# A change to a kernel

A Trainium2 kernel in raw Bass. Each change is traced through the code before it is run; then its result is given, and at the end why.

## The inputs

From the reference program:

~~~python
D_MODEL = 1024
BATCH = 1
SEQ = 1024
DEPTH = 2
N_A = max(1, DEPTH // 2)
N_B = DEPTH - N_A
D_CONV = D_MODEL
CONV_K = 3
N_HEADS = 16
HEAD_DIM = D_MODEL // N_HEADS
D_ATTN = N_HEADS * HEAD_DIM
Q_BLOCK = 128
EPS = 1e-6
DEPTH_2 = 1
HEAD_DIM_2 = 64
SWA_HEADS = 8
SWA_KV_HEADS = 2
SWA_GROUP = SWA_HEADS // SWA_KV_HEADS
WINDOW = 128
DIFF_HEADS = 4
DIFF_VDIM = 2 * HEAD_DIM_2
BLOCK = 128
D_FF = 2816
CONV_WIDTH = 3
RMS_EPS = 1e-6
NEG_INF = -1e30
SWA_Q = SWA_HEADS * HEAD_DIM_2
SWA_KV = SWA_KV_HEADS * HEAD_DIM_2
DIFF_QK = DIFF_HEADS * 2 * HEAD_DIM_2
DIFF_V = DIFF_HEADS * DIFF_VDIM
IN_COLS = SWA_Q + 2 * SWA_KV + 2 * DIFF_QK + DIFF_V + 2 * D_MODEL
_drawn_inputs = setup_inputs
def setup_inputs(seed=0):
    out = dict(first_inputs(seed))
    for name, value in second_inputs(seed + 1).items():
        if name != "x":
            out[name + "_2"] = value
    return out
def setup_inputs(seed=0):
    import zlib
    import numpy as np
    out = dict(_drawn_inputs(seed))
    spreads = {}
    factors = {'a_mod_b': 3.803,
     'a_norm_g': 3.612,
     'kv_mod_b': 8.0,
     'kv_norm_g': 8.0,
     'b_mod_b': 8.0,
     'b_norm_g': 8.0,
     'final_norm_g': 2.803,
     'norm1_g_2': 8.0,
     'swa_sinks_2': 200.0,
     'diff_subln_g_2': 45.981,
     'norm2_g_2': 8.0,
     'conv_b_2': 25.121,
     'final_g_2': 22.742}
    for name, (base, spread) in spreads.items():
        noise = np.random.default_rng([zlib.crc32(name.encode()), seed]).standard_normal(out[name].shape)
        drawn = base * np.exp(spread * noise) if base else spread * noise
        out[name] = __import__('jax').numpy.asarray(drawn.astype(out[name].dtype))
    for name, factor in factors.items():
        out[name] = (out[name] * factor).astype(out[name].dtype)
    return out
~~~

## The kernel

This version passes the check below. Parts that the changes do not touch are left out, as marked.

~~~python
from contextlib import ExitStack
import numpy as np
import concourse.bass as bass
from concourse import mybir
F32 = mybir.dt.float32
F32R = mybir.dt.float32r
ALU = mybir.AluOpType
ACT = mybir.ActivationFunctionType
AX_X = mybir.AxisListType.X
P = 128
T = 1024
D = 1024
# ... lines 13 to 24 left out
FC = D_FF // P
# ... lines 26 to 67 left out
U_IN2 = U_BOUT + 2 * KC
U_BRANCH = U_IN2 + 34
U_OUT2 = U_BRANCH + KC
U_FFN = U_OUT2 + 2 * KC
# ... lines 72 to 86 left out
SEVENS = {U_IN2: 15, U_FFN: FC - 2}
LAST_IN2 = SEVENS[U_IN2] - 1
# ... lines 89 to 94 left out
QK = 4
SUM_AT = 4
P1, P2, P6, P5, P7, P4, P3 = range(7)
# ... lines 98 to 184 left out
        before = [used[b] for b in takes if used[b] is not None]
# ... lines 186 to 192 left out
def program(nc, a, out, known):
    names = {}
    ctx = ExitStack()
    with ctx:
# ... lines 197 to 204 left out
        def at(name, offset, shape, dt=F32):
            return nc.alloc_sbuf_tensor_at(name, [P] + shape, dt, offset=offset)
# ... lines 207 to 302 left out
        def hn_of(n, x):
            if n in ("n1", "n2"):
                hf, j = divmod(x, KC)
                return opBf[:, 0, j, HALF:T] if hf else opBf[:, j // QK, j % QK, 0:HALF]
            return hn[:, x % 2, :]
        def seven_raw(i, row, k_half):
            w = (w_raw, w_odd)[i % 2]
            return w[:, row, QK * k_half:QK * (k_half + 1), :].rearrange("p k n -> p (k n)")
        def seven_sum(which):
            return X[:, {P5: 0, P6: 1, P7: 4, P3: 5}[which], HALF:T]
        def seven_source(i, which):
            if which in (P1, P2, P4):
                return seven_raw(i, which == P4, which != P1)
            return seven_sum(which)
        def seven_weight(q, i, which, part):
            if which < 2:
                return w_first[:, which, part, :]
            if which == P3:
                return Xr[:, 2 + part, HALF:T]
            if which == P7 and q == U_IN2 and i == LAST_IN2:
                return Xr[:, part, HALF:T]
            return Xr[:, {P6: 0, P5: 4, P7: 6, P4: 2}[which] + part, 0:HALF]
        def token_sum(which, c):
            return opBf[:, {P5: 0, P7: 0, P6: 0, P4: 1}[which], (QK if which == P6 else 0) + c,
                        slice(0, HALF) if which in (P5, P4) else slice(HALF, T)]
        def token_part(which, part, c):
            lower, upper = slice(0, HALF), slice(HALF, T)
            if which == P1:
                return opA[:, part, c, lower]
            if which in (P2, P3):
                return opA[:, part, QK + c, lower if which == P2 else upper]
            if part:
                return opB[:, {P5: 0, P7: 0, P6: 0, P4: 1}[which], (QK if which == P6 else 0) + c,
                           lower if which in (P5, P4) else upper]
            return {P6: opB[:, 1, c, upper], P5: opB[:, 1, QK + c, upper],
                    P7: opA[:, 0, c, upper], P4: opA[:, 1, c, upper]}[which]
        def seven_bank(i, which):
            return (0 if i % 2 else 4) + {P1: 0, P6: 0, P7: 0, P2: 1, P5: 2, P3: 2, P4: 3}[which]
# ... lines 341 to 349 left out
        def in2_stage(row, part):
            return opB[:, part, QK + 2 * row:QK + 2 * row + 2, 0:HALF]
        def in2_plain(row):
            return opBf[:, 0, QK + 2 * row:QK + 2 * row + 2, 0:HALF]
# ... lines 354 to 357 left out
        def z_part(f, part, hf):
            return opB[:, part, QK + 2 * (f % 2) + hf, 0:HALF]
# ... lines 360 to 372 left out
        pe_done, act_done, dve_done, pool_done = sem("pe_done"), sem("act_done"), sem("dve_done"), sem("pool_done")
# ... lines 374 to 405 left out
        def at(*name):
            return known.get(name, 0)
# ... lines 408 to 441 left out
        def second_loads(sp):
# ... lines 443 to 448 left out
            def diff_keys(q):
                j, m = diff_map(q)
                slot = key_slot(q)
                if q == 1:
                    sp.wait_ge(pe_done, at("seven", U_IN2, LAST_IN2, P3))
# ... lines 454 to 461 left out
            def swa_keys_values(g):
                if g:
                    sp.wait_ge(pe_done, at("seven", U_IN2, LAST_IN2, P3))
# ... lines 465 to 495 left out
            sp.wait_ge(pe_done, at("seven", U_IN2, LAST_IN2, P1))
# ... lines 497 to 499 left out
            sp.wait_ge(pe_done, at("seven", U_IN2, LAST_IN2, P7))
            sp.wait_ge(dve_done, at("seven_w", U_IN2, LAST_IN2, P3))
            query_half(0, 0, 1)
            swa_keys_values(0)
            sp.wait_ge(pe_done, at("seven", U_IN2, LAST_IN2, P4))
# ... lines 505 to 508 left out
            sp.wait_ge(pe_done, at("seven", U_IN2, LAST_IN2, P3))
# ... lines 510 to 891 left out
        def second_dve(dve):
            def swa_probs(x):
# ... lines 894 to 899 left out
                else:
                    dve.wait_ge(pool_done, at("seven_sum", U_IN2, LAST_IN2, P3))
# ... lines 902 to 1011 left out
        def _(sp):
# ... lines 1013 to 1111 left out
            def reload_half_spilled(q, j):
                for hf in range(2):
                    sp.wait_ge(x_half[hf], at("x_half", q, hf))
                if q == U_FFN:
                    sp.wait_ge(pe_done, at("seven", q, SEVENS[q] - 1, P3))
# ... lines 1117 to 1130 left out
            def seven_load(q, i):
# ... lines 1132 to 1136 left out
                else:
                    sp.wait_ge(dve_done, at("seven_w", q, i - 2, P4 if i > 2 else P2))
                    sp.wait_ge(pool_done, at("seven_sum", q, i - 2, P3))
# ... lines 1140 to 1143 left out
            def z_load(hf, g, k):
                f = FGROUPS[g][0] + k
                sp.wait_ge(z_stored[f % 2], at("z_stored", f))
                if (hf, g) == (0, 0):
                    sp.wait_ge(pe_done, at("seven", U_FFN, SEVENS[U_FFN] - 1, P1 if k < QK else P2))
# ... lines 1149 to 1152 left out
                else:
                    sp.wait_ge(pe_done, at("seven", U_FFN, SEVENS[U_FFN] - 1, P3))
# ... lines 1155 to 1171 left out
            for u in range(2, len(UNITS)):
# ... lines 1173 to 1184 left out
                if u == U_IN2 + 4:
                    spill_half(U_IN2, 1)
                    spill_rstd()
                    for i in range(SEVENS[U_IN2]):
# ... lines 1189 to 1208 left out
                if u == U_DOWN:
                    spill_half(U_FFN, 1)
                    for i in range(SEVENS[U_FFN]):
                        seven_load(U_FFN, i)
                    sp.wait_ge(dve_done, at("seven_w", U_FFN, SEVENS[U_FFN] - 2, P4))
                    sp.wait_ge(pool_done, at("seven_sum", U_FFN, SEVENS[U_FFN] - 2, P3))
# ... lines 1215 to 1248 left out
        def _(pool):
# ... lines 1250 to 1270 left out
            def split(u):
# ... lines 1272 to 1277 left out
                if u in (U_DOWN, U_DOWN + 1):
                    pool.wait_ge(pe_done, at("seven", U_FFN, SEVENS[U_FFN] - 1, (P1, P2)[u - U_DOWN]))
                    pool.wait_ge(dve_done, at("seven_w", U_FFN, SEVENS[U_FFN] - 1, P4))
# ... lines 1281 to 1346 left out
            def second_pool():
                far = -MASKED * 512
                for hf in range(2):
                    w = bias[:, hf, :].rearrange("p (b k) -> p b k", b=NQ)
                    pool.wait_ge(pe_done, at("seven", U_IN2, LAST_IN2 - 1, P7))
# ... lines 1352 to 1367 left out
                for g in range(2):
                    if g:
                        pool.wait_ge(pe_done, at("seven", U_IN2, LAST_IN2, P3))
                    else:
                        pool.wait_ge(pe_done, at("seven", U_IN2, LAST_IN2, P5))
                        pool.wait_ge(dve_done, at("seven_w", U_IN2, LAST_IN2, P3))
# ... lines 1374 to 1401 left out
                                       diff_diag[:, NQ * (h % 2):NQ * (h % 2) + NQ, :], ALU.add).then_inc(pool_done, 1)
                    step(pool_done, "sec_sq_eps", h)
                def low(h):
                    j, hf = divmod(h, 2)
                    t = slice(hf * HALF, (hf + 1) * HALF)
                    pool.wait_ge(act_done, at("sec_ohi", h))
                    pool.wait_ge(pool_done, now(pool_done))
                    pool.tensor_tensor(opA[:, 1, 4 + j, t], half_tile(h)[:, 1, :], opA[:, 0, 4 + j, t].bitcast(F32),
                                       ALU.subtract).then_inc(pool_done, 1)
                    step(pool_done, "sec_out", h)
                def branch_split(n):
                    u = U_BRANCH + n
                    pool.wait_ge(w_in[u % 2], at("w_in", u))
                    pool.wait_ge(pool_done, now(pool_done))
                    pool.tensor_copy(branch_part(n, 0), branch_raw(n)).then_inc(pool_done, 1)
                    step(pool_done)
                    pool.wait_ge(pool_done, now(pool_done))
                    pool.tensor_tensor(branch_part(n, 1), branch_raw(n), branch_part(n, 0).bitcast(F32), ALU.subtract).then_inc(pool_done, 1)
                    step(pool_done, "split", u)
                pool.wait_ge(dve_done, at("sec_p", SWA_STEPS - 1, 0))
                for t in range(SWA_STEPS, SECOND_STEPS):
                    if t in (SWA_STEPS + NT + 1, SWA_STEPS + 2 * NT + 1):
                        branch_split((t - SWA_STEPS) // NT - 1)
                    if SWA_STEPS <= t - 1 < STEPS:
                        own_scale(t - 1)
                    if squared_at(t) is not None:
                        square_eps(squared_at(t))
                    if half_at(t, RMS_LAG + 1) is not None:
# ... lines 1430 to 1435 stand in the diff
                    pool.wait_ge(seven_in[i % 2], at("seven_in", q, i))
                    if i:
                        pool.wait_ge(dve_done, at("seven_w", q, i - 1, which))
                    else:
                        pool.wait_ge(x_half[1], at("x_half", q, 1))
                        pool.wait_ge(dve_done, at("xn", NORM_OF[q], 2 * KC - 1))
                    pool.wait_ge(pool_done, now(pool_done))
                    pool.tensor_tensor(seven_sum(which), in0, in1, op).then_inc(pool_done, 1)
                    step(pool_done, "seven_sum", q, i, which)
            for u in range(len(UNITS)):
                if u == U_BOUT:
                    stick_consts()
                for q in SEVENS:
                    if u == q + 4:
                        for i in range(SEVENS[q]):
                            weight_sums(q, i)
                if u == U_BRANCH:
                    second_pool()
                if u not in SPLIT_BY_DVE and u not in NO_UNIT and u not in AHEAD:
                    split(u)
                if u == U_BOUT + 1:
                    stick_pool()
        @block.tensor
        def _(pe):
            def product(ps, hi_w, lo_w, rhs, chunks, k0, name, ready=None, hf=0, norms=()):
                for k in range(chunks):
                    if k == SUM_AT:
                        for n in norms:
# ... lines 1464 to 1532 left out
            def sevens(q, i):
                def products(which, start, stop):
                    pe.wait_ge(dve_done, at("seven_w", q, i, which))
                    if i == 0 and which in (P5, P6, P7, P4):
                        pe.wait_ge(dve_done, at("token_lo", q, which, QK - 1))
                    for c in range(QK):
                        for n, (w, part) in enumerate(((0, 0), (1, 0), (0, 1))):
                            ins = pe.matmul(PS[:, seven_bank(i, which), :], seven_weight(q, i, which, w)[:, c * P:(c + 1) * P],
                                            token_part(which, part, c), start=(start and c == 0 and n == 0),
                                            stop=(stop and c == QK - 1 and n == 2), skip_group_check=True)
# ... lines 1543 to 1550 left out
                elif i < 2:
                    pe.wait_ge(act_done, at("in2_copy", in2_unit(i - 2, 0)))
                else:
                    pe.wait_ge(act_done, at("snap", q, i - 2, 2))
                    pe.wait_ge(dve_done, at("block", q, i - 2, 0, 0))
                values_out(0)
                products(P1, True, False)
                products(P2, True, True)
                pe.wait_ge(act_done, at("snap", q, i, 0))
                products(P6, False, False)
                if i < 2 and q == U_FFN:
                    pe.wait_ge(dve_done, at("fz", i, 1))
                elif i < 2:
                    pe.wait_ge(act_done, at("in2_copy", in2_unit(i - 2, 1)))
# ... lines 1565 to 1568 left out
                products(P5, True, False)
# ... lines 1570 to 1573 left out
                pe.wait_ge(act_done, at("snap", q, i, 1))
                products(P7, False, True)
                products(P4, True, True)
                pe.wait_ge(dve_done, at("block", q, i, 1, 1))
                products(P3, False, True)
            def turn_block(i, row):
                u, first = in2_unit(i, row), seven_bank(i, P1) + 2 * row
# ... lines 1581 to 1586 left out
            def down(hf, g, n):
# ... lines 1588 to 1590 left out
                if hf == 0 and g == 0:
                    pe.wait_ge(dve_done, at("fz", FC - 2, 1) if n < 4 else at("block", U_FFN, SEVENS[U_FFN] - 1, 0, 1))
# ... lines 1593 to 1706 left out
            for i in range(SEVENS[U_IN2]):
# ... lines 1708 to 1724 left out
            for i in range(SEVENS[U_FFN]):
# ... lines 1726 to 1742 left out
        def _(act):
# ... lines 1744 to 1912 left out
            def weight_high(q, i, which):
                if i >= SEVENS[q]:
                    return
                if which in (P1, P2, P4):
                    act.wait_ge(seven_in[i % 2], at("seven_in", q, i))
                else:
                    act.wait_ge(pool_done, at("seven_sum", q, i, which))
                if i:
                    act.wait_ge(pe_done, at("seven", q, i - 1, which))
                elif which < 2:
                    act.wait_ge(pe_done, at("unit", q + 3, 1))
                else:
                    act.wait_ge(x_half[which == P3], at("x_half", q, int(which == P3)))
                    act.wait_ge(dve_done, at("xn", NORM_OF[q], 2 * KC - 1))
                if (q, i, which) == (U_IN2, LAST_IN2, P7):
                    act.wait_ge(dve_done, at("seven_w", q, i, P5))
                    act.wait_ge(pool_done, at("seven_sum", q, i, P3))
                act.wait_ge(act_done, now(act_done))
                act.activation(seven_weight(q, i, which, 0), seven_source(i, which), ACT.Copy).then_inc(act_done, 1)
                step(act_done, "seven_hi", q, i, which)
            def token_high(q, which, c):
                act.wait_ge(dve_done, at("token_sum", q, which, c))
                if which in (P7, P4):
                    act.wait_ge(pe_done, at("unit", q + 1, 1))
                act.wait_ge(act_done, now(act_done))
                act.activation(token_part(which, 0, c), token_sum(which, c), ACT.Copy).then_inc(act_done, 1)
                step(act_done, "token_hi", q, which, c)
            def snap(q, i, n):
                act.wait_ge(pe_done, at("seven", q, i, (P1, P6, P7)[n]))
                if n < 2 and i:
                    act.wait_ge(dve_done, at("block", q, i - 1, 0, n))
                elif n == 2 and q == U_FFN and i:
                    act.wait_ge(dve_done, at("fz", i + 1, 0))
                elif n == 2 and q == U_IN2:
                    u = in2_unit(i - 2, 1)
                    if in2_kind(u) == "value":
                        act.wait_ge(pe_done, at("v_T", u))
                    elif in2_kind(u) == "parts":
                        act.wait_ge(dve_done, at("in2_lo", u))
                if q == U_IN2 and i == 0:
                    act.wait_ge(rstd_out, at("rstd_out"))
                act.wait_ge(act_done, now(act_done))
                act.activation(block_tile(q, i, 1)[:, 0:HALF] if n == 2 else M[1][:, n * HALF:(n + 1) * HALF],
                               PS[:, seven_bank(i, P1), :], ACT.Copy).then_inc(act_done, 1)
                step(act_done, "snap", q, i, n)
            def in2_copy(i, row):
                u = in2_unit(i, row)
                act.wait_ge(pe_done, at("unit", u, 1))
                act.wait_ge(dve_done, at("lo", "n1", 2 * KC - 1))
                act.wait_ge(act_done, now(act_done))
                act.activation(block_tile(U_IN2, i, row)[:], banks(bank(u, 0)), ACT.Copy).then_inc(act_done, 1)
                step(act_done, "in2_copy", u)
            def in2_use(i, row):
                u, tile = in2_unit(i, row), block_tile(U_IN2, i, row)
                kind = in2_kind(u)
                if i >= 0 and kind != "value":
                    act.wait_ge(dve_done, at("block", U_IN2, i, row, 0))
                    act.wait_ge(dve_done, at("block", U_IN2, i, row, 1))
                if i > -2:
                    act.wait_ge(in2_stored[row], at("in2_stored", in2_unit(i - 1, row)))
                else:
                    act.wait_ge(pe_done, at("unit", U_IN2 + 1, 1))
                act.wait_ge(act_done, now(act_done))
                if kind == "value":
                    act.wait_ge(pe_done, at("v_T", u))
                    first = seven_bank(i, P1) + 2 * row
                    act.activation(in2_plain(row), PS[:, first:first + 2, :], ACT.Copy).then_inc(act_done, 1)
                    step(act_done, "in2_used", u)
                elif kind == "gate":
                    act.activation(in2_plain(row), halves_of(tile[:]), ACT.Sigmoid).then_inc(act_done, 1)
                    step(act_done, "in2_used", u)
                else:
                    act.activation(in2_stage(row, 0), halves_of(tile[:]), ACT.Copy, scale=in2_scale(in2_place(u))).then_inc(act_done, 1)
                    step(act_done, "in2_used", u)
            def in2_store(i, row):
                u = in2_unit(i, row)
                n = in2_place(u)
                act.wait_ge(act_done, at("in2_used", u))
                if in2_kind(u) == "parts":
                    act.wait_ge(dve_done, at("in2_lo", u))
                    dram, row0 = (q2_dram, n * P) if n < 8 else (k2_dram, (n - 8) * P)
                    for part in range(2):
                        act.dma_start(halves_of(dram[part, row0:row0 + P, :]), in2_stage(row, part).bitcast(F32)).then_inc(in2_stored[row], 16)
                        step(in2_stored[row], "in2_stored", u, by=16)
                elif in2_kind(u) == "value":
                    dst = va_dram if n == 13 else vd_dram[n - 14]
                    act.dma_start(halves_of(dst), in2_plain(row)).then_inc(in2_stored[row], 16)
                    step(in2_stored[row], "in2_stored", u, by=16)
                else:
                    act.dma_start(halves_of(gate_dram[n - 18]), in2_plain(row)).then_inc(in2_stored[row], 16)
                    step(in2_stored[row], "in2_stored", u, by=16)
            def in2_act():
                q = U_IN2
                weight_high(q, 0, P4)
                token_high(q, P5, 0)
                token_high(q, P6, 0)
                weight_high(q, 0, P6)
                weight_high(q, 0, P5)
                token_high(q, P5, 1)
# ... lines 2012 to 2024 stand in the diff
                for c in range(QK):
                    token_high(q, P4, c)
# ... lines 2027 to 2048 stand in the diff
                    weight_high(q, i, P3)
                    if not turned[0]:
                        in2_use(i - 1, 0)
                    weight_high(q, i + 1, P2)
                    if not turned[1]:
                        in2_use(i - 1, 1)
                    snap(q, i, 1)
                    weight_high(q, i + 1, P6)
                    weight_high(q, i + 1, P5)
                    for row in range(2):
                        if turned[row]:
                            in2_use(i - 1, row)
                    in2_store(i - 1, 0)
                    snap(q, i, 2)
                    in2_store(i - 1, 1)
                    weight_high(q, i + 1, P7)
                    weight_high(q, i + 1, P4)
                for row in range(2):
                    in2_use(SEVENS[q] - 1, row)
                    in2_store(SEVENS[q] - 1, row)
            def act_hl(u, former, scale):
                act.wait_ge(pe_done, at("unit", u, 1))
                if former is not None:
                    act.wait_ge(stored[former % 2], at("stored", former))
                act.wait_ge(act_done, now(act_done))
                act.activation(stage[:, u % 2, 0, :], banks(bank(u, 0)), ACT.Copy, scale=scale).then_inc(act_done, 1)
                step(act_done, "hl_hi", u)
            def store_hl(u, dram, row0):
# ... lines 2077 to 2122 left out
            def gelu(f, hf):
                act.wait_ge(dve_done, at("fconv", f, hf))
                act.wait_ge(act_done, now(act_done))
                act.activation(yt[:, hf, :], yt[:, hf, :], ACT.Gelu).then_inc(act_done, 1)
                step(act_done, "fg", f, hf)
            def z_high(f, hf):
                act.wait_ge(dve_done, at("fz", f, hf))
                if f >= 2:
                    act.wait_ge(z_stored[f % 2], at("z_stored", f - 2))
                else:
                    act.wait_ge(pe_done, at("unit", U_FFN + 1, 1))
                act.wait_ge(act_done, now(act_done))
                act.activation(z_part(f, 0, hf), yt[:, hf, :], ACT.Copy).then_inc(act_done, 1)
                step(act_done, "fh", f, hf)
            def z_store(f):
                act.wait_ge(dve_done, at("fl", f, 1))
                act.wait_ge(act_done, at("fh", f, 1))
                for part in range(2):
                    src = opB[:, part, QK + 2 * (f % 2):QK + 2 * (f % 2) + 2, 0:HALF].bitcast(F32)
                    act.dma_start(z_dram[f, part].rearrange("p (h t) -> p h t", h=2), src).then_inc(z_stored[f % 2], 16)
                    step(z_stored[f % 2], "z_stored", f, by=16)
            def first_tap(f, hf):
                if f >= 2:
                    act.wait_ge(dve_done, at("block", U_FFN, f - 2, 0, hf))
                if f:
                    act.wait_ge(dve_done, at("fl", f - 1, hf))
                act.wait_ge(act_done, now(act_done))
                w, b = C["conv_w_2"] + 2 * FC + f, C["conv_b_2"] + f
                act.activation(yt[:, hf, :], M[0][:, hf * HALF:(hf + 1) * HALF], ACT.Identity, bias=cols[:, b:b + 1],
                               scale=cols[:, w:w + 1]).then_inc(act_done, 1)
                step(act_done, "ft", f, hf)
            q = U_FFN
            weight_high(q, 0, P4)
            token_high(q, P5, 0)
            token_high(q, P6, 0)
            weight_high(q, 0, P6)
            weight_high(q, 0, P5)
            token_high(q, P5, 1)
            token_high(q, P6, 1)
            weight_high(q, 0, P7)
            weight_high(q, 0, P3)
            for c in (2, 3):
                token_high(q, P5, c)
                token_high(q, P6, c)
            weight_high(q, 0, P1)
            weight_high(q, 0, P2)
            first_copies(*CLASSIC[0])
            for hf in range(2):
                first_tap(0, hf)
            for hf in range(2):
                gelu(0, hf)
            for c in range(QK):
                token_high(q, P7, c)
            snap(q, 0, 0)
            for c in range(QK):
                token_high(q, P4, c)
            first_copies(*CLASSIC[1])
            snap(q, 0, 1)
            for hf in range(2):
# ... lines 2182 to 2205 stand in the diff
                weight_high(q, i, P3)
                gelu(f - 1, 1)
                z_high(f - 1, 1)
                weight_high(q, i + 1, P2)
                first_tap(f, 0)
                z_store(f - 1)
                snap(q, i, 1)
                weight_high(q, i + 1, P6)
                gelu(f, 0)
                weight_high(q, i + 1, P5)
                snap(q, i, 2)
                weight_high(q, i + 1, P7)
                weight_high(q, i + 1, P4)
                z_high(f, 0)
                first_tap(f, 1)
            gelu(FC - 1, 1)
            z_high(FC - 1, 1)
            z_store(FC - 1)
            def column_rstd(hf):
                r = small[:, RS + NQ * hf:RS + NQ * hf + NQ]
                act.wait_ge(pe_done, at("norm_sum", "fin2", hf))
                act.wait_ge(act_done, now(act_done))
                act.activation(r, PS[:, 2 * hf, 0:NQ], ACT.Ln, bias=small[:, EPS_COL:EPS_COL + 1],
                               scale=1.0 / D).then_inc(act_done, 1)
                step(act_done)
                act.wait_ge(act_done, now(act_done))
                act.activation(r, r, ACT.Exp, scale=-0.5).then_inc(act_done, 1)
                step(act_done, "rstd", "fin2", hf)
# ... lines 2234 to 2242 left out
        def _(dve):
# ... lines 2244 to 2542 left out
            def weight_low(q, i, which):
                if i >= SEVENS[q]:
                    return
                dve.wait_ge(act_done, at("seven_hi", q, i, which))
                dve.wait_ge(dve_done, now(dve_done))
                dve.tensor_tensor(seven_weight(q, i, which, 1), seven_source(i, which), seven_weight(q, i, which, 0).bitcast(F32),
                                  ALU.subtract).then_inc(dve_done, 1)
                step(dve_done, "seven_w", q, i, which)
            def token_low(q, which, c):
# ... lines 2552 to 2555 left out
                step(dve_done, "token_lo", q, which, c)
            def token_sums(q, c):
                b11, b12 = hn_of(NORM_OF[q], c), hn_of(NORM_OF[q], KC + c)
                b21, b22 = hn_of(NORM_OF[q], QK + c), hn_of(NORM_OF[q], KC + QK + c)
                for which, out_of, in0, in1 in ((P5, b11, b12, b11), (P7, b12, b22, b12), (P6, b22, b22, b11),
                                                (P4, b21, b21, b22)):
# ... lines 2562 to 2564 left out
            def block_sum(q, i, row, hf):
                which, n = {(0, 0): (P2, 0), (0, 1): (P3, 1), (1, 0): (P4, 2), (1, 1): (P5, 2)}[row, hf]
                dve.wait_ge(pe_done, at("seven", q, i, which))
                dve.wait_ge(act_done, at("snap", q, i, n))
                if q == U_IN2:
                    u = in2_unit(i - 2, row)
                    if in2_kind(u) == "value":
                        dve.wait_ge(pe_done, at("v_T", u))
                    else:
                        dve.wait_ge(act_done, at("in2_used", u))
                tile = block_tile(q, i, row)
                former = block_tile(q, i, 1)[:, 0:HALF] if n == 2 else M[1][:, n * HALF:(n + 1) * HALF]
                dve.wait_ge(dve_done, now(dve_done))
                dve.tensor_tensor(tile[:, hf * HALF:(hf + 1) * HALF], former, PS[:, seven_bank(i, which), :],
                                  ALU.add).then_inc(dve_done, 1)
                step(dve_done, "block", q, i, row, hf)
            def in2_low(i, row):
                u, tile = in2_unit(i, row), block_tile(U_IN2, i, row)
                if in2_kind(u) != "parts":
                    return
                dve.wait_ge(act_done, at("in2_used", u))
                dve.wait_ge(dve_done, now(dve_done))
                dve.scalar_tensor_tensor(out=in2_stage(row, 1), in0=halves_of(tile[:]), scalar=in2_scale(in2_place(u)),
                                         in1=in2_stage(row, 0).bitcast(F32), op0=ALU.mult, op1=ALU.subtract).then_inc(dve_done, 1)
                step(dve_done, "in2_lo", u)
            def in2_dve():
                q = U_IN2
                token_sums(q, 0)
                weight_low(q, 0, P4)
                token_sums(q, 1)
                weight_low(q, 0, P6)
                weight_low(q, 0, P5)
                token_sums(q, 2)
                weight_low(q, 0, P7)
                weight_low(q, 0, P3)
                token_sums(q, 3)
                weight_low(q, 0, P1)
                weight_low(q, 0, P2)
# ... lines 2603 to 2627 stand in the diff
                    block_sum(q, i, 0, 1)
            def scale_x(n, gname, j, hf):
                t = slice(hf * HALF, (hf + 1) * HALF)
                c = C[gname] + j
                dve.wait_ge(rstd_in, at("rstd_in"))
                dve.wait_ge(x_back[j], at("x_back", 1, j))
                dve.wait_ge(dve_done, now(dve_done))
                dve.scalar_tensor_tensor(out=X[:, j, t], in0=X[:, j, t], scalar=cols[:, c:c + 1],
                                         in1=M[1][:, t], op0=ALU.mult, op1=ALU.mult).then_inc(dve_done, 1)
                step(dve_done, "x_" + n, j, hf)
            dve.wait_ge(pool_done, at("q_scales"))
            in2_dve()
            second_dve(dve)
            dve.wait_ge(gates_in, at("gates_in"))
            for n in range(KC):
                u = U_BRANCH + n
                s = u % 2
                if n == KC - 3:
                    dve.wait_ge(gates_late, at("gates_late"))
                for hf in range(2):
                    t = slice(hf * HALF, (hf + 1) * HALF)
                    dve.wait_ge(pe_done, at("unit", u, 1))
                    if n:
                        dve.wait_ge(act_done, at("mh", n - 1, hf))
                    dve.wait_ge(dve_done, now(dve_done))
                    dve.tensor_tensor(d_o[:, hf, :], gates[:, n, t], PS[:, 2 * s + hf, :], ALU.mult).then_inc(dve_done, 1)
                    step(dve_done)
                    dve.wait_ge(pe_done, at("sec_pv", STEPS - 1, second_pieces(STEPS - 1) - 1))
# ... lines 2656 to 2686 left out
            def z_low(f, hf):
                dve.wait_ge(act_done, at("fh", f, hf))
                dve.wait_ge(dve_done, now(dve_done))
                dve.tensor_tensor(z_part(f, 1, hf), yt[:, hf, :], z_part(f, 0, hf).bitcast(F32), ALU.subtract).then_inc(dve_done, 1)
                step(dve_done, "fl", f, hf)
            def other_taps(f, hf):
                t0 = hf * HALF
                dve.wait_ge(act_done, at("ft", f, hf))
                for tap, back in ((1, 1), (0, 2)):
                    lo = max(0, back - t0)
                    w = C["conv_w_2"] + tap * FC + f
                    dve.wait_ge(dve_done, now(dve_done))
                    dve.scalar_tensor_tensor(out=yt[:, hf, lo:], in0=M[0][:, t0 + lo - back:t0 + HALF - back],
                                             scalar=cols[:, w:w + 1], in1=yt[:, hf, lo:], op0=ALU.mult,
                                             op1=ALU.add).then_inc(dve_done, 1)
                    step(dve_done, "fconv", f, hf)
            def gated(f, hf):
                dve.wait_ge(act_done, at("fg", f, hf))
                dve.wait_ge(dve_done, now(dve_done))
                dve.tensor_tensor(yt[:, hf, :], yt[:, hf, :], M[3][:, hf * HALF:(hf + 1) * HALF], ALU.mult).then_inc(dve_done, 1)
                step(dve_done, "fz", f, hf)
            q = U_FFN
            token_sums(q, 0)
            weight_low(q, 0, P4)
            token_sums(q, 1)
            weight_low(q, 0, P6)
            weight_low(q, 0, P5)
            token_sums(q, 2)
            weight_low(q, 0, P7)
            weight_low(q, 0, P3)
            token_sums(q, 3)
            weight_low(q, 0, P1)
            weight_low(q, 0, P2)
            for hf in range(2):
                other_taps(0, hf)
            for c in range(QK):
                token_low(q, P6, c)
            for c in range(QK):
                token_low(q, P5, c)
            first_product(*CLASSIC[0])
            for c in range(QK):
                token_low(q, P7, c)
            for c in range(QK):
# ... lines 2730 to 2761 stand in the diff
                weight_low(q, i + 1, P4)
                z_low(f, 0)
                block_sum(q, i, 0, 1)
            other_taps(FC - 1, 1)
            gated(FC - 1, 1)
            z_low(FC - 1, 1)
            def row_out(tb):
                c = RS + tb
                row = M[ROW_PLACES[tb % 4]]
                dve.wait_ge(act_done, at("rstd", "fin2", tb // NQ))
                dve.wait_ge(pe_done, at("row_T", tb))
                dve.wait_ge(g_in, at("g_in"))
                if tb >= 4:
                    dve.wait_ge(row_gone[tb % 4], at("row_gone", tb - 4))
                dve.wait_ge(dve_done, now(dve_done))
                dve.scalar_tensor_tensor(out=row[:].rearrange("p (e d) -> p e d", e=2),
                                         in0=PS[:, row_bank(tb):row_bank(tb) + 2, :], scalar=small[:, c:c + 1],
                                         in1=g_rows[:, :, HALF:T], op0=ALU.mult, op1=ALU.mult).then_inc(dve_done, 1)
                step(dve_done, "row_out", tb)
            for j in range(KC):
                residual("fin2", down_unit(0, 2, j), GATE2, j, 0, 2)
                if j:
                    sq_add("fin2", j - 1, 0)
            sq_add("fin2", KC - 1, 0)
            for j in range(KC):
                residual("fin2", down_unit(1, 2, j), GATE2, j, 1, 2)
                if j:
                    sq_add("fin2", j - 1, 1)
# ... lines 2790 to 2807 left out
~~~

## The check

Each version is built for the chip and then run in the instruction-level simulator with its race detector on. The run must end, and the outputs must be finite and agree with the reference within bounds. A version can fail by a data race, a semaphore race, a deadlock, NaN or inf, wrong values, a read of memory that it has not written, or a refusal by the build. The simulator fills memory that was never written with NaN and refuses most reads of bytes that still belong to an earlier tile.

## Change 1, to the kernel above

~~~diff
--- before.py
+++ after.py
@@ -1430,6 +1430,8 @@
                         low(half_at(t, RMS_LAG + 1))
                 pool.wait_ge(pe_done, at("sec_T", last_piece(STEPS - 2)))
             def weight_sums(q, i):
+                if (q, i) == (U_IN2, 1):
+                    pool.wait_ge(dve_done, at("token_lo", q, P4, QK - 1))
                 a11, a12, a21, a22 = (seven_raw(i, r, k) for r in range(2) for k in range(2))
                 for which, in0, in1, op in ((P5, a21, a22, ALU.add), (P6, seven_sum(P5), a11, ALU.subtract),
                                             (P7, a11, a21, ALU.subtract), (P3, a12, seven_sum(P6), ALU.subtract)):
@@ -2012,13 +2014,14 @@
                 token_high(q, P6, 1)
                 weight_high(q, 0, P7)
                 weight_high(q, 0, P3)
-                for c in (2, 3):
-                    token_high(q, P5, c)
-                    token_high(q, P6, c)
+                token_high(q, P5, 2)
+                token_high(q, P6, 2)
+                for row in range(2):
+                    in2_copy(-2, row)
                 weight_high(q, 0, P1)
                 weight_high(q, 0, P2)
-                for row in range(2):
-                    in2_copy(-2, row)
+                token_high(q, P5, 3)
+                token_high(q, P6, 3)
                 for c in range(QK):
                     token_high(q, P7, c)
                 snap(q, 0, 0)
@@ -2027,22 +2030,36 @@
                 for row in range(2):
                     in2_copy(-1, row)
                 snap(q, 0, 1)
-                for row in range(2):
+                for row in (1, 0):
                     in2_use(-2, row)
                 weight_high(q, 1, P1)
                 weight_high(q, 1, P2)
-                for row in range(2):
+                snap(q, 0, 2)
+                for row in (1, 0):
                     in2_store(-2, row)
-                snap(q, 0, 2)
                 weight_high(q, 1, P6)
                 weight_high(q, 1, P5)
+                snap(q, 1, 0)
+                weight_high(q, 1, P7)
+                weight_high(q, 1, P4)
+                weight_high(q, 2, P1)
                 for row in range(2):
                     in2_use(-1, row)
-                weight_high(q, 1, P7)
-                weight_high(q, 1, P4)
+                snap(q, 1, 1)
+                weight_high(q, 1, P3)
+                weight_high(q, 2, P2)
                 for row in range(2):
                     in2_store(-1, row)
-                for i in range(1, SEVENS[q]):
+                weight_high(q, 2, P6)
+                in2_use(0, 0)
+                weight_high(q, 2, P5)
+                snap(q, 1, 2)
+                in2_use(0, 1)
+                for row in range(2):
+                    in2_store(0, row)
+                weight_high(q, 2, P7)
+                weight_high(q, 2, P4)
+                for i in range(2, SEVENS[q]):
                     turned = [in2_kind(in2_unit(i - 1, row)) == "value" for row in range(2)]
                     snap(q, i, 0)
                     weight_high(q, i + 1, P1)
@@ -2182,24 +2199,41 @@
                 z_high(0, hf)
             weight_high(q, 1, P1)
             weight_high(q, 1, P2)
+            weight_high(q, 1, P6)
+            weight_high(q, 1, P5)
+            snap(q, 0, 2)
             for hf in range(2):
                 first_tap(1, hf)
+            weight_high(q, 1, P7)
+            weight_high(q, 1, P4)
             z_store(0)
-            snap(q, 0, 2)
-            weight_high(q, 1, P6)
-            weight_high(q, 1, P5)
             for hf in range(2):
                 gelu(1, hf)
+            snap(q, 1, 0)
             for hf in range(2):
                 z_high(1, hf)
             first_tap(2, 0)
-            weight_high(q, 1, P7)
-            weight_high(q, 1, P4)
+            weight_high(q, 1, P3)
+            weight_high(q, 2, P1)
+            snap(q, 1, 1)
+            gelu(2, 0)
+            first_tap(2, 1)
             z_store(1)
-            gelu(2, 0)
             z_high(2, 0)
-            first_tap(2, 1)
-            for i in range(1, SEVENS[q]):
+            gelu(2, 1)
+            weight_high(q, 2, P2)
+            snap(q, 1, 2)
+            z_high(2, 1)
+            weight_high(q, 2, P6)
+            weight_high(q, 2, P5)
+            first_tap(3, 0)
+            weight_high(q, 2, P7)
+            weight_high(q, 2, P4)
+            z_store(2)
+            gelu(3, 0)
+            z_high(3, 0)
+            first_tap(3, 1)
+            for i in range(2, SEVENS[q]):
                 f = i + 2
                 snap(q, i, 0)
                 weight_high(q, i + 1, P1)
@@ -2603,25 +2637,43 @@
                 for which in (P6, P5, P7, P4):
                     for c in range(QK):
                         token_low(q, which, c)
-                for row in range(2):
-                    in2_low(-2, row)
+                in2_low(-2, 1)
+                weight_low(q, 1, P1)
                 block_sum(q, 0, 1, 1)
+                in2_low(-2, 0)
+                weight_low(q, 1, P2)
                 block_sum(q, 0, 0, 0)
-                for which in (P1, P2, P6, P5):
-                    weight_low(q, 1, which)
+                weight_low(q, 1, P6)
+                weight_low(q, 1, P5)
+                block_sum(q, 0, 1, 0)
+                block_sum(q, 0, 0, 1)
+                weight_low(q, 1, P7)
+                weight_low(q, 1, P4)
                 for row in range(2):
                     in2_low(-1, row)
-                for i in range(SEVENS[q]):
-                    if i:
-                        weight_low(q, i + 1, P1)
-                        weight_low(q, i, P3)
-                        block_sum(q, i, 0, 0)
-                        in2_low(i - 1, 0)
-                        weight_low(q, i + 1, P2)
-                        in2_low(i - 1, 1)
-                        weight_low(q, i + 1, P6)
-                        weight_low(q, i + 1, P5)
-                        block_sum(q, i, 1, 1)
+                weight_low(q, 2, P1)
+                block_sum(q, 1, 0, 0)
+                weight_low(q, 1, P3)
+                weight_low(q, 2, P2)
+                weight_low(q, 2, P6)
+                in2_low(0, 0)
+                weight_low(q, 2, P5)
+                block_sum(q, 1, 1, 1)
+                in2_low(0, 1)
+                block_sum(q, 1, 1, 0)
+                weight_low(q, 2, P7)
+                weight_low(q, 2, P4)
+                block_sum(q, 1, 0, 1)
+                for i in range(2, SEVENS[q]):
+                    weight_low(q, i + 1, P1)
+                    weight_low(q, i, P3)
+                    block_sum(q, i, 0, 0)
+                    in2_low(i - 1, 0)
+                    weight_low(q, i + 1, P2)
+                    in2_low(i - 1, 1)
+                    weight_low(q, i + 1, P6)
+                    weight_low(q, i + 1, P5)
+                    block_sum(q, i, 1, 1)
                     weight_low(q, i + 1, P7)
                     block_sum(q, i, 1, 0)
                     weight_low(q, i + 1, P4)
@@ -2730,32 +2782,54 @@
                 token_low(q, P4, c)
             for hf in range(2):
                 z_low(0, hf)
+            block_sum(q, 0, 1, 1)
+            other_taps(1, 0)
             weight_low(q, 1, P1)
-            block_sum(q, 0, 1, 1)
-            for hf in range(2):
-                other_taps(1, hf)
+            other_taps(1, 1)
+            weight_low(q, 1, P2)
             block_sum(q, 0, 0, 0)
-            weight_low(q, 1, P2)
             first_product(*CLASSIC[1])
             weight_low(q, 1, P6)
             weight_low(q, 1, P5)
-            for hf in range(2):
-                z_low(1, hf)
+            block_sum(q, 0, 0, 1)
+            z_low(1, 0)
+            block_sum(q, 0, 1, 0)
+            weight_low(q, 1, P7)
+            z_low(1, 1)
             other_taps(2, 0)
-            for i in range(SEVENS[q]):
+            weight_low(q, 1, P4)
+            gated(2, 0)
+            other_taps(2, 1)
+            weight_low(q, 1, P3)
+            z_low(2, 0)
+            gated(2, 1)
+            block_sum(q, 1, 1, 1)
+            weight_low(q, 2, P1)
+            block_sum(q, 1, 0, 0)
+            z_low(2, 1)
+            weight_low(q, 2, P2)
+            block_sum(q, 1, 1, 0)
+            other_taps(3, 0)
+            weight_low(q, 2, P6)
+            weight_low(q, 2, P5)
+            block_sum(q, 1, 0, 1)
+            weight_low(q, 2, P7)
+            gated(3, 0)
+            weight_low(q, 2, P4)
+            z_low(3, 0)
+            for i in range(2, SEVENS[q]):
                 f = i + 2
-                if i:
-                    other_taps(f - 1, 1)
-                    weight_low(q, i + 1, P1)
-                    weight_low(q, i, P3)
-                    gated(f - 1, 1)
-                    block_sum(q, i, 0, 0)
-                    z_low(f - 1, 1)
-                    weight_low(q, i + 1, P2)
-                    other_taps(f, 0)
-                    weight_low(q, i + 1, P6)
-                    weight_low(q, i + 1, P5)
-                    block_sum(q, i, 1, 1)
+                other_taps(f - 1, 1)
+                weight_low(q, i + 1, P1)
+                weight_low(q, i, P3)
+                gated(f - 1, 1)
+                block_sum(q, i, 0, 0)
+                z_low(f - 1, 1)
+                weight_low(q, i + 1, P2)
+                other_taps(f, 0)
+                weight_low(q, i + 1, P6)
+                weight_low(q, i + 1, P5)
+                block_sum(q, i, 1, 1)
                 weight_low(q, i + 1, P7)
                 block_sum(q, i, 1, 0)
                 gated(f, 0)
~~~

### Trace

1. Hunks in order.
   - Pool, `weight_sums`: one added wait on `dve_done` at `(U_IN2, 1)`.
   - ACT, `in2_act` start: `in2_copy(-2, row)` moves before `weight_high(q, 0, P1)`, and the c=3 `token_high` calls move after P2. Touches block tiles, `w_first` and opB.
   - ACT, `in2_act` trips 0 and 1: snaps, uses, stores and weights are reordered, i=1 is unrolled, and the loop starts at 2.
   - ACT, FFN: the same unrolling for i=1, touching M[1], `yt`, `z_part` and the row 1 tile.
   - DVE, `in2_dve` and FFN: `block_sum`, `weight_low`, `in2_low`, `other_taps`, `gated` and `z_low` are reordered, with i=0 and 1 unrolled.

2. Call sets: is anything dropped or doubled?
   - IN2 ACT i=1 has snap 0, 1, 2; P3 of 1; P1, P2, P6, P5, P7, P4 of 2; and use and store of 0.
   - IN2 DVE i=0 has blocks (1,1), (0,0), (1,0), (0,1). i=1 has (0,0), (1,1), (1,0), (0,1). All low weights of 1 and 2 are present.
   - FFN ACT has taps 1, 2 and 3, `gelu` up to (3,0), `z_high` up to (3,0) and `z_store` 0 to 2. The loop at i=2 continues with `gelu(3, 1)`.
   - FFN DVE ends with `z_low(3, 0)`, and the loop begins with `other_taps(3, 1)`. The sets are complete.

3. Pool wait: can `token_lo(P4, 3)` depend on `weight_sums(q, 1)`? DVE reaches it after the low weights of trip 0 and all `token_low`. ACT reaches `token_high(P4, c)` before any `weight_high(q, 1, …)`. Trip 0 sums are already issued. No cycle.

4. IN2 start. `in2_copy(-2, row)` waits on `unit` and on `lo n1`, both of which it names itself, and it was already ahead of `snap(0, 0)`. `token_high(P5, 3)` waits on `token_sum`. DVE runs `token_sums(q, 3)` before `weight_low(q, 0, P1)`, so neither direction blocks. Writing opB[1,7,upper] and opB[1,3,upper] later cannot hit the c=3 sum inputs, which lie in [0,3], [1,3,lower] and [0,7,upper].

5. IN2 trip 0. ACT runs use(-2,1), use(-2,0), P1 and P2 of 1, then `snap(q, 0, 2)`. The snap overwrites `block_tile(q, 0, 1)[:, 0:HALF]`. Was the old unit's tile read? ACT's own use precedes it, and the snap waits on `at("in2_lo", u)` for a parts unit. DVE does `in2_low(-2, 1)` first, then `weight_low(q, 1, P1)`, then `block_sum(q, 0, 1, 1)`, which needs that snap. No mutual wait arises, because `in2_low(-2, 0)` is needed only by `in2_store(-2, 0)`, after the snap. Block (0,0) follows `in2_low(-2, 0)` on DVE, under `dve.wait_ge(dve_done, now(dve_done))`.

6. PE's P3 of trip 0 waits on block (1,1), which DVE now does early. Block (0,1) waits on P3. Between them DVE needs highs P2, P6 and P5 of 1. P2 precedes snap(0,2) on ACT, while P6 and P5 follow the stores. These need PE only through P6 and P5 of trip 0. Progress holds.

7. IN2 trip 1. `snap(q, 1, 0)` needs seven(1,P1), whose bank wait is `in2_copy`, and block (0,0,0); both are earlier. `in2_use(-1, row)` waits on the store of -2, which is issued. `snap(q, 1, 1)` needs block (0,0,1) and PE P6; low P6 of 1 is before that block on DVE. `in2_store(-1, row)` needs `in2_low(-1, row)`, which comes after lows P7 and P4 of 1, whose highs are ahead on ACT.

8. `in2_use(0, 0)` needs blocks (0,0,0) and (0,0,1) plus the store of (-1,0); all are earlier. DVE's `in2_low(0, 0)` precedes low P5 of 2, and ACT gives the use before that high. `snap(q, 1, 2)` guards the old unit (-1,1), used and lowered before. DVE block (1,1,1) takes the snap, then `in2_low(0, 1)` takes the use after it. The orders match. If a trip 0 unit is a value, the use waits on `v_T`; the PE turning lines are left out, but both uses still follow `snap(q, 1, 1)`. Staging reuse is closed by `in2_stored[row]`, one semaphore per row, so swapping rows mixes no increments.

9. FFN trip 0. `snap(q, 0, 2)` has no `fz` wait at i=0. Could the earlier place overwrite something `first_product(*CLASSIC[1])` needs? The earlier order already had this snap ahead of `gelu(1, hf)`, and that product's `fz(1)` feeds later ACT work, so both orders place the write first. What it newly passes is `first_tap(1, hf)`, a reader of M[0] with output `yt`, and not a reader of the tile at column 0 that `gated` takes from M[3].

10. M[0]: `block_sum(q, 0, 0, 0)` comes after both `other_taps(1, …)`, the second of which reads columns 510 upward. Both wait on `ft`, so ACT has read too. For f=2, `other_taps(2, 1)` precedes `block_sum(q, 1, 0, 0)`. `other_taps(3, 0)` reads M[0][0:511] at most, before `block_sum(q, 1, 0, 1)` writes columns 512 upward. Disjoint.

11. M[3]: is `snap(q, 1, 2)` safe against `gated(2, 0)`? It waits on `at("fz", i + 1, 0)`, which is fz(2,0). `block_sum(q, 0, 1, 0)` precedes `gated(2, 0)`. `block_sum(q, 1, 1, 1)` writes the upper half after `gated(2, 1)`. M[1] halves are guarded by block (0,0,n) in `snap`.

12. FFN deadlock walk.
    - DVE at `block_sum(q, 0, 0, 1)` needs PE P3, released by (1,1).
    - `z_low(1, 0)` needs z_high(1,0), after snap(1,0), which needs PE P1 of 1 and block (0,0,0); those are met.
    - `other_taps(2, 0)` needs first_tap(2,0), which waits on fl(1,0), just done.
    - `gated(2, 0)` needs gelu(2,0), after snap(1,1). PE P6 of 1 needs low P6, already done.
    - `z_low(2, 0)` needs z_high(2,0), after z_store(1), which waits on fl(1,1), done.
    - `gated(2, 1)` needs gelu(2,1), next on ACT; then snap(1,2) and z_high(2,1) in turn.
    - `gated(3, 0)` needs gelu(3,0), after highs P7 and P4 of 2 and `z_store(2)`, whose fl(2,1) precedes. No loop.

13. Bank reuse: FFN DVE now does block (0,0,1) before (0,1,0), while the general order is the reverse. PE lines near P5 and P7 are left out. Could trip 2 write bank 7 before (0,1,0) reads it? `products(P1, …)` of trip 2 waits on `seven_w(q, 2, P1)`. That low weight is issued after `block_sum(q, 0, 1, 0)`, and each DVE step waits on the whole counter. So every bank read of trip 0 is complete. IN2 has the same property, with `weight_low(q, 2, P1)` after all four blocks, and for trip 3 `weight_low(q, 3, P1)` follows the blocks of trip 1.

14. Raw weights: `seven_load` for i=2 waits on seven_w(0,P2), still the last of trip 0; for i=3 it waits on seven_w(1,P4). Raw reads of trip 1 are P1, P2 and P4 in that order, with each high inside the low's wait, and pool's by `seven_sum P3`. X sums are reused only after `seven_w(q, i - 1, which)`. `z_part` slot 0 for f=2 waits on `z_stored(0)`; `yt` rewrites wait on `fl`.

15. Weighing: the arithmetic is the same, and every moved access keeps a named semaphore or a counter order that covers it. The riskiest new access is the swapped FFN bank read of block (0,1,0), closed by `pe.wait_ge(dve_done, at("seven_w", q, i, which))` for trip 2. Residual doubt lies in the left-out PE value turning and tile map. The forecast is a pass.

Verdict before the run: it passes the check (chance of passing: 88 in 100).

### Result

The version passed the check. It also gave the right result on a Trainium2 chip.

## Why change 1 passed

A near version deadlocked:

~~~text
DeadlockException: Deadlock detected!
simulate(): machine quiescent with 5 timeline(s) still parked — deadlock:
  Core 0: ACT waits for DVE, DVE waits for ACT.
  Core 0: ACT is stuck at I-19985 (EventSemaphore, just before kernel.py:1957): dve_done (Sem102) is 798 and must be >= 801. DVE I-25491 (TensorTensor, kernel.py:2612) would add 1, but comes 1 instruction after I-25490, where DVE is stuck; 1156 more instructions would add to it.
[cut]
~~~

From that version to this one:

~~~diff
--- before.py
+++ after.py
@@ -2031,10 +2031,10 @@
                     in2_copy(-1, row)
                 snap(q, 0, 1)
-                for row in range(2):
+                for row in (1, 0):
                     in2_use(-2, row)
                 weight_high(q, 1, P1)
                 weight_high(q, 1, P2)
                 snap(q, 0, 2)
-                for row in range(2):
+                for row in (1, 0):
                     in2_store(-2, row)
                 weight_high(q, 1, P6)
@@ -2638,8 +2638,8 @@
                     for c in range(QK):
                         token_low(q, which, c)
+                in2_low(-2, 1)
                 weight_low(q, 1, P1)
                 block_sum(q, 0, 1, 1)
-                for row in range(2):
-                    in2_low(-2, row)
+                in2_low(-2, 0)
                 weight_low(q, 1, P2)
                 block_sum(q, 0, 0, 0)
~~~

The easiest place to break was trip 0 of the U_IN2 loop. `snap(q, 0, 2)` on ACT overwrites the row 1 tile, so for a "parts" unit it waits on `at("in2_lo", u)` with `u = in2_unit(-2, 1)`. `block_sum(q, 0, 1, 1)` on DVE waits on that snap. The passing version puts `in2_low(-2, 1)` before that block, so DVE can supply the count first.

The near version issued `weight_low(q, 1, P1)`, `block_sum(q, 0, 1, 1)`, then `in2_low(-2, 0)` and `in2_low(-2, 1)`. With `dve_done` at 798 after the weight, the block would make 799 and the two lows 800 and 801. ACT's "is 798 and must be >= 801" is therefore the wait for `in2_low(-2, 1)`. The TensorTensor at I-25491, one instruction behind the stuck I-25490, fits the block, whose wait needs the snap. The message gives no function names, but the count and the opcode match these lines.

The rule comes from the code and the message: an engine's queue cannot pass a stuck wait, so the increment another engine needs must precede any wait on that engine's later work. Here the weight's own high is issued ahead of the snap, so it closes no cycle.

The trace in hindsight. The forecast was right. Step 5 decided it: it names the snap's wait on `in2_lo`, puts `in2_low(-2, 1)` ahead of `block_sum(q, 0, 1, 1)`, and finds no mutual wait.

Step 9 is false in "What it newly passes is `first_tap(1, hf)`": the snap also moves ahead of `z_store(0)`. That store reads `z_part` slices of opB, not the snapped tile.

Steps 8 and 9 rest on the left-out body of `block_tile`, step 8 also on the left-out PE turning lines. The passing run, on simulator and chip, settles those doubts for this version.

To carry over. When a loop trip is unrolled and reordered on two engines, check for each wait on the other engine that the increment it needs is issued there before any wait on this engine's later work; do it row by row, since one row's low part may block while the other's does not.
